# A change to a kernel

A Trainium2 kernel in Tile. Each change is traced through the code before it is run; then its result is given, and at the end why.

## The inputs

From the reference program:

~~~python
D_MODEL = 1024
BATCH = 1
SEQ = 256
DEPTH = 1
MEM_LEN = 256
CHUNK = 128
SG_GROUPS = 8
SG_GROUP_DIM = 64
SG_WIDTH = SG_GROUPS * SG_GROUP_DIM
MLA_HEADS = 8
MLA_NOPE = 64
MLA_ROPE = 32
MLA_V = 64
MLA_QK = MLA_NOPE + MLA_ROPE
MLA_Q_RANK = 384
MLA_KV_RANK = 256
MLA_WIDTH = MLA_HEADS * MLA_V
MEM_HEADS = 4
MEM_HEAD_DIM = 128
MEM_WIDTH = MEM_HEADS * MEM_HEAD_DIM
N_BRANCH = 3
D_FF = 2816
ROPE_BASE = 10000.0
EPS = 1e-6
Q_BLOCK = 128
NEG = -1e30
COL_U = 0
COL_V = COL_U + SG_WIDTH
COL_CQ = COL_V + SG_WIDTH
COL_CKV = COL_CQ + MLA_Q_RANK
COL_KR = COL_CKV + MLA_KV_RANK
COL_QM = COL_KR + MLA_ROPE
COL_GATE = COL_QM + MEM_WIDTH
IN_COLS = COL_GATE + N_BRANCH * D_MODEL
GRID_W = 64
CTX_LEN = 256
N_MIXERS = 2
CONV_WIDTH = 3
GLA_HEADS = 4
GLA_DK_TOT = D_MODEL // 2
GLA_DV_TOT = D_MODEL
GLA_DK = GLA_DK_TOT // GLA_HEADS
GLA_DV = GLA_DV_TOT // GLA_HEADS
GLA_GATE_RANK = 16
GLA_TAU = 16.0
GLA_CHUNK = 64
D_FF_2 = -(-8 * D_MODEL // (3 * 256)) * 256
N_ADA = 6
def setup_inputs(seed=0):
    out = dict(first_inputs(seed))
    for name, value in second_inputs(seed + 1).items():
        if name != "x":
            out[name + "_2"] = value
    return out
def setup_inputs(seed=0):
    import zlib
    import numpy as np
    out = dict(_drawn_inputs(seed))
    spreads = {}
    factors = {'b_gate': 8.0,
     'sg_ln_g': 28.644,
     'sg_ln_b': 64.0,
     'mla_cq_norm': 8.0,
     'mla_ckv_norm': 8.0,
     'mla_q_norm': 8.0,
     'mla_k_norm': 8.0,
     'mem_norm': 8.0,
     'mem_q_norm': 8.0,
     'mem_k_norm': 8.0,
     'ffn2_norm': 3.046,
     'ada_b_2': 3.959,
     'norm1_g_2': 5.463,
     'norm2_g_2': 64.0,
     'final_g_2': 7.825,
     'sg_b': 5.055}
    for name, (base, spread) in spreads.items():
        noise = np.random.default_rng([zlib.crc32(name.encode()), seed]).standard_normal(out[name].shape)
        drawn = base * np.exp(spread * noise) if base else spread * noise
        out[name] = __import__('jax').numpy.asarray(drawn.astype(out[name].dtype))
    for name, factor in factors.items():
        out[name] = (out[name] * factor).astype(out[name].dtype)
    return out
~~~

## The kernel

This version passes the check below. Parts that the changes do not touch are left out, as marked.

~~~python
from contextlib import ExitStack
import concourse.bass as bass
import concourse.tile as tile
from concourse import mybir
from concourse._compat import with_exitstack
from concourse.masks import make_identity
F32 = mybir.dt.float32
F32R = mybir.dt.float32r
I32 = mybir.dt.int32
AF = mybir.ActivationFunctionType
ALU = mybir.AluOpType
AX = mybir.AxisListType
PSUM = bass.MemoryType.PSUM
T = 256
D = 1024
KD = 8
FF = 2816
KF = 22
EPS = 1e-6
NEG = -1e30
H = 8
QK = 96
MH = 4
ROPE_INV = [
    1.0, 0.56234133, 0.31622776, 0.17782794, 0.1, 0.056234132, 0.031622775, 0.017782794,
    0.01, 0.0056234132, 0.0031622776, 0.0017782794, 0.001, 0.0005623413, 0.00031622776, 0.00017782794,
]
TWO_PI_PARTS = (6.28125, 0.00193023681640625, 5.066394805908203e-06, 3.968374073792802e-09)
_ROUND = 12582912.0
WARM = (9, 9)
class Unit:
    def __init__(self, weights, pe, before=None, uses=()):
        self.weights, self.pe, self.before, self.uses = weights, pe, before, uses
@with_exitstack
def block_kernel(ctx: ExitStack, tc: tile.TileContext, A: dict, out: bass.AP):
    nc = tc.nc
    act = nc.scalar.activation
    tt = nc.vector.tensor_tensor
    stt = nc.vector.scalar_tensor_tensor
    ts = nc.vector.tensor_scalar
    ptt = nc.gpsimd.tensor_tensor
    mm = nc.tensor.matmul
    ADD, SUB, MUL, MAX = ALU.add, ALU.subtract, ALU.mult, ALU.max
    ctx.enter_context(tc.manual_schedule())
    pers = ctx.enter_context(tc.tile_pool(name="pers", bufs=1))
    wp = ctx.enter_context(tc.tile_pool(name="wp", bufs=3))
    sm = ctx.enter_context(tc.tile_pool(name="sm", bufs=2))
    ps = ctx.enter_context(tc.tile_pool(name="ps", bufs=8, space=PSUM))
    def bank(shape):
        return ps.tile(shape, F32, tag="bank", name="bank")
    def small(n, tag, bufs=2):
        return sm.tile([128, n], F32, tag=tag, name=tag, bufs=bufs)
    M = (slice(0, 128), slice(128, 256))
    def wsrc(w, k0, k1, c0, c1):
        return w[128 * k0:128 * k1, c0:c1].rearrange("(k p) f -> p k f", p=128)
    class Weight:
        def __init__(self, src, a, b, gain=None):
            self.src, self.a, self.b, self.gain = src, a, b, gain
        def load(self):
            if self.src is None:
                return
            self.raw = wp.tile([128, self.a, self.b], F32, tag="raw", name="raw")
            nc.sync.dma_start(self.raw, self.src)
        def split(self):
            if self.src is None:
                return
            a = self.a
            self.hi = wp.tile([128, a, self.b], F32R, tag="whi", name="whi")
            self.lo = wp.tile([128, a, self.b], F32R, tag="wlo", name="wlo")
# ... lines 70 to 85 left out
    def mm3(o, sh, sl, mh, ml, start, stop):
        mm(o, sh, mh, start=start, stop=False)
        mm(o, sh, ml, start=False, stop=False)
        mm(o, sl, mh, start=False, stop=stop)
    def kouter(groups, mh, ml, n, ks=None):
        for k in (range(n) if ks is None else ks):
            for p, w, cs in groups:
                mm3(p, w.hi[:, k, cs], w.lo[:, k, cs], mh(k), ml(k), k == 0, k == n - 1)
    def tokmajor(p, sh, sl, w, t, k0, n, cs=slice(None)):
        s = slice(128 * t, 128 * t + 128)
        for k in range(k0, k0 + w.a):
            wh, wl = w.hi[:, k - k0, cs], w.lo[:, k - k0, cs]
            mm(p, sh(k)[:, s], wh, start=(k == 0), stop=False)
            mm(p, sh(k)[:, s], wl, start=False, stop=False)
            mm(p, sl(k)[:, s], wh, start=False, stop=(k == n - 1))
    sides = []
    state = {"split": 0, "load": 0, "real": 0}
    def side(g):
        sides.append(g)
        return g
    def wait(n):
        for _ in range(n):
            yield
    def step_sides():
        for g in list(sides):
            try:
                next(g)
            except StopIteration:
                sides.remove(g)
    def finish(g):
        for _ in g:
            pass
        if g in sides:
            sides.remove(g)
    def loads(n):
        while state["load"] < min(n, len(stream)):
            stream[state["load"]].load()
            state["load"] += 1
    def splits(limit):
        while state["split"] < len(stream):
            w = stream[state["split"]]
            real = isinstance(w, Weight)
            if real and state["real"] >= limit:
                return
            state["split"] += 1
            state["real"] += real
            yield from w.split()
            loads(state["split"] + 3)
    def plan(units):
        real = []
        for n, u in enumerate(units):
            stream.extend(u.weights)
            real.extend(w for w in u.weights if isinstance(w, Weight))
            for w in (*u.weights, *u.uses):
                w.until = n
            u.last = len(real)
        for n, u in enumerate(units):
            u.free = next((i for i, w in enumerate(real) if w.until > n), len(real))
    def run(units):
        for u in units:
# ... lines 146 to 150 left out
            for r in gen:
                if r is not None:
                    post = r
                else:
                    step_sides()
            jobs = [j for j in (splits(u.free + 3), post) if j is not None]
# ... lines 157 to 163 left out
    ident = pers.tile([128, 128], F32, name="ident")
    make_identity(nc, ident)
    ones = pers.tile([128, 128], F32, name="ones")
    nc.vector.memset(ones, 1.0)
    warm = small(1, "warm", 1)
    act(warm, ones[:, 0:1], AF.Silu)
    def rsqrt(dst, ssum, n, scale):
        a, h, t = small(n, "rq_a"), small(n, "rq_h"), small(n, "rq_t")
        i = sm.tile([128, n], I32, tag="rq_i", name="rq_i")
        ts(a, ssum, scale, EPS, op0=MUL, op1=ADD)
        ts(i, a.bitcast(I32), 1, None, op0=ALU.arith_shift_right)
        ts(h, a, -0.5, None, op0=MUL)
        ts(dst.bitcast(I32), i, -1, 0x5F3759DF, op0=MUL, op1=ADD)
        for _ in range(3):
            tt(t, dst, dst, op=MUL)
            tt(t, t, h, op=MUL)
            stt(dst, t, 1.5, dst, op0=ADD, op1=MUL)
    xT = pers.tile([128, KD, T], F32, name="xT")
    NX = T + 2
    X = {}
    def xparts():
        X["h"] = pers.tile([128, KD, NX], F32R, tag="xhi", name="xhi")
        X["l"] = pers.tile([128, KD, NX], F32R, tag="xlo", name="xlo")
    def parts_of(h, l, n=T):
        return (lambda k: h[:, k, 0:n]), (lambda k: l[:, k, 0:n])
    def feed(k, g):
        xk = xT[:, k, :]
        xh, xl = X["h"][:, k, 0:T], X["l"][:, k, 0:T]
        act(xh, xk, AF.Copy, scale=g)
        stt(xl, xk, g, xh.bitcast(F32), op0=MUL, op1=SUB)
        if k == 0:
            X["sq"] = sm.tile([128, T], F32, tag="sqacc", name="sqacc")
            act(X["sq"], xk, AF.Square)
        else:
            sq = sm.tile([128, T], F32, tag="sq", name="sq")
            act(sq, xk, AF.Square)
            ptt(X["sq"], X["sq"], sq, op=ADD)
    def norm_col():
        pc = bank([128, 2])
        for t in range(2):
            mm(pc[:, t:t + 1], X["sq"][:, 128 * t:128 * t + 128], ones[:, 0:1], start=True, stop=True)
        rc = small(2, "rcol")
        rsqrt(rc, pc, 2, 1.0 / D)
        X["rc"] = rc
        X["rw"] = []
        for t in range(2):
            rw = sm.tile([128, 128], F32, tag="rw", name="rw")
            ts(rw, ones, rc[:, t:t + 1], None, op0=MUL)
            X["rw"].append(rw)
    def norm_row(half=False):
        pb = bank([128, T])
        for t in range(2):
            mm(pb[:, 128 * t:128 * t + 128], X["rw"][t], ident, start=True, stop=True)
        X["rb"] = sm.tile([128, T], F32, tag="rb", name="rb", bufs=1)
        act(X["rb"], pb, AF.Copy)
        if half:
            X["rh"] = sm.tile([128, T], F32, tag="rh", name="rh", bufs=1)
            act(X["rh"], pb, AF.Copy, scale=0.5)
    def bc2(ap, n=2):
        return ap.unsqueeze(1).to_broadcast([128, n, T])
    prow = pers.tile([128, 128], F32, name="prow")
    prow2 = pers.tile([40, 128], F32, name="prow2")
    pcol = pers.tile([128, 128], F32, name="pcol")
    pcol2 = pers.tile([128, 40], F32, name="pcol2")
    silc = pers.tile([128, 8], F32, name="silc")
    COL = {}
    at = 0
    VECS = (("mix_norm", 8), ("mem_norm", 8), ("ffn2_norm", 8), ("norm1_g_2", 8), ("norm2_g_2", 8),
# ... lines 232 to 236 left out
    NROW = at
    def load_params():
        for name, n in VECS:
            src = A[name]
            if name == "sg_b":
                src = src[0]
            elif name == "conv_w_2":
                src = src[0].rearrange("t (n p) -> (t n) p", p=128)
            else:
                src = src[0].rearrange("(n p) -> n p", p=128)
            nc.gpsimd.dma_start(prow[COL[name]:COL[name] + n, :], src)
        nc.gpsimd.dma_start(prow2, A["ada_b_2"][0, 0:5120].rearrange("(n p) -> n p", p=128))
    def params():
        pt = bank([128, NROW])
        nc.tensor.transpose(pt, prow[:NROW, :], ident[:NROW, :NROW])
        nc.vector.tensor_copy(pcol[:, 0:NROW], pt)
        pt = bank([128, 40])
        nc.tensor.transpose(pt, prow2, ident[:40, :40])
        nc.vector.tensor_copy(pcol2, pt)
        act(silc, pcol[:, COL["c_2"]:COL["c_2"] + 8], AF.Silu)
    def col(name, i=0):
        return pcol[:, COL[name] + i:COL[name] + i + 1]
    adac = pers.tile([128, 40], F32, name="adac")
    ACC = {}
    class Ada:
        def __init__(self, c, k2):
            self.c, self.k2 = c, k2
        def load(self):
            self.raw = wp.tile([128, 2, 1024], F32, tag="raw", name="araw")
            nc.sync.dma_start(self.raw, wsrc(A["ada_w_2"][0], 2 * self.k2, 2 * self.k2 + 2,
                                             1024 * self.c, 1024 * self.c + 1024))
        def split(self):
            for j in range(2):
                k = 2 * self.k2 + j
                if k == 0:
                    if "done" in ACC:
                        finish(ACC["done"])
                    ACC["a"] = sm.tile([128, 1024], F32, tag="adacc", name="adacc", bufs=1)
                    ts(ACC["a"], self.raw[:, 0, :], silc[:, 0:1], None, op0=MUL)
                else:
                    stt(ACC["a"], self.raw[:, j, :], silc[:, k:k + 1], ACC["a"], op0=MUL, op1=ADD)
                yield
            if self.k2 == 3:
                ACC["done"] = side(self.done())
        def done(self):
            for _ in range(4):
                yield
            acc = ACC["a"]
            if self.c < 5:
                pc = bank([128, 8])
                for j in range(8):
                    mm(pc[:, j:j + 1], acc[:, 128 * j:128 * j + 128], ones[:, 0:1], start=True, stop=True)
                tt(adac[:, 8 * self.c:8 * self.c + 8], pc, pcol2[:, 8 * self.c:8 * self.c + 8], op=ADD)
            else:
                for j in range(2):
                    pb = bank([128, 512])
                    mm(pb, ones, acc[:, 512 * j:512 * j + 512], start=True, stop=True)
                    g2 = ACC["g2b"][:, 512 * j:512 * j + 512]
                    tt(g2, pb, g2, op=ADD)
    g1p = pers.tile([128, 8], F32, name="g1p")
    g2p = pers.tile([128, 8], F32, name="g2p")
    stage = {}
    def open_pool(name, bufs):
        stage[name] = tc.tile_pool(name=name, bufs=bufs)
        return stage[name].__enter__()
    def close_pool(*names):
        for name in names:
            stage.pop(name).__exit__(None, None, None)
    H_ = {}
    def swiglu_post(pg, pu, i, n):
        rr = bc2(X["rb"], n)
        gr = H_["tmp"].tile([128, 2, T], F32, tag="gr", name="gr")[:, 0:n, :]
        tt(gr, pg, rr, op=MUL)
        act(gr, gr, AF.Silu)
        yield
        tt(gr, gr, pu, op=MUL)
        hh, hl = H_["hh"][:, i:i + n, :], H_["hl"][:, i:i + n, :]
        act(hh, gr, AF.Copy)
        yield
        tt(hl, gr, hh.bitcast(F32), op=SUB)
    def open_hid(n):
        def f():
            H_["tmp"] = open_pool("tmp" + n, 2)
            hid = H_["pool"] = open_pool("hid" + n, 1)
            H_["hh"] = hid.tile([128, KF, T], F32R, name="hh")
            H_["hl"] = hid.tile([128, KF, T], F32R, name="hl")
        return f
    def ffn_up_units(w, n, first=None):
        us = []
        banks = {}
        def wt(j):
            return [Weight(wsrc(w, 0, 8, c0 + 256 * j, c0 + 256 * j + 256), 8, 256) for c0 in (0, FF)]
        def pe0(*ws):
            b = [[bank([128, T]) for m in range(2)] for _ in ws]
            banks[0] = b
            kouter([(b[q][m], ws[q], M[m]) for q in range(2) for m in range(2)], *parts_of(X["h"], X["l"]), KD)
            yield
        def post0(pg, pu):
            norm_row(True)
            for m in range(2):
                yield from swiglu_post(banks[0][0][m].unsqueeze(1), banks[0][1][m].unsqueeze(1), m, 1)
            yield from swiglu_post(pg, pu, 2, 2)
        def pe(j, q):
            def f(wt_):
                p = bank([128, 2, T])
                banks[j, q] = p
                for m in range(2):
                    kouter([(p[:, m, :], wt_, M[m])], *parts_of(X["h"], X["l"]), KD)
                    if m == 0:
                        yield
                if j == 1 and q == 0:
                    norm_col()
                elif q == 1:
                    pg = banks.pop((j, 0))
                    yield post0(pg, p) if j == 1 else swiglu_post(pg, p, 2 * j, 2)
            return f
        us.append(first(banks) if first else Unit(wt(0), pe0, before=open_hid(n)))
        for j in range(1, KF // 2):
            for q, wq in enumerate(wt(j)):
                us.append(Unit([wq], pe(j, q)))
        return us
    def ffn_down_units(w, gain, before=None):
        us = []
        banks = {}
        def pe(mp, k0, k1):
            def f(wt_):
                if k0 == 0:
                    banks[mp] = [bank([128, T]) for _ in range(2)]
                hh, hl = H_["hh"], H_["hl"]
                for m in range(2):
                    for k in range(k0, k1):
                        mm3(banks[mp][m], wt_.hi[:, k - k0, M[m]], wt_.lo[:, k - k0, M[m]],
                            hh[:, k, :], hl[:, k, :], k == 0, k == KF - 1)
                    if m == 0:
                        yield
                if k1 == KF:
                    yield post(mp)
            return f
        def post(mp):
            for m in range(2):
                i = 2 * mp + m
                y = H_["tmp"].tile([128, T], F32, tag="y", name="y")
                tt(y, banks[mp][m], X["rh"], op=MUL)
                tt(xT[:, i, :], xT[:, i, :], y, op=ADD)
                feed(i, gain(i))
                yield
        for mp in range(4):
            for k0, k1 in ((0, 8), (8, 16), (16, KF)):
                us.append(Unit([Weight(wsrc(w, k0, k1, 256 * mp, 256 * mp + 256), k1 - k0, 256)], pe(mp, k0, k1),
                               before=before if mp == 0 and k0 == 0 else None))
        return us
    mkT = pers.tile([128, MH, T], F32, name="mkT")
    mv = pers.tile([128, 2, 512], F32, name="mv")
    MEM = {}
    class MemRows:
        def load(self):
            MEM["raw"] = wp.tile([128, 2, D], F32, tag="raw", name="m_tm")
            nc.sync.dma_start(MEM["raw"], A["mem"][0].rearrange("(t p) f -> p t f", p=128))
        def split(self):
            MEM["side"] = side(mem_prep())
            yield
    def mem_prep():
        for _ in range(4):
# ... lines 400 to 402 left out
        mh = mp.tile([128, KD, T], F32R, name="mh")
        ml = mp.tile([128, KD, T], F32R, name="ml")
        MEM["h"], MEM["l"] = mh, ml
        sh = small(4, "msh", 1)
        for q in range(4):
            px = bank([128, 2, T])
            for j in range(2):
                k = 2 * q + j
                for t in range(2):
                    nc.tensor.transpose(px[:, j, 128 * t:128 * t + 128], raw[:, t, 128 * k:128 * k + 128], ident)
            for j in range(2):
                k = 2 * q + j
                act(mh[:, k, :], px[:, j, :], AF.Copy, scale=col("mem_norm", k))
                stt(ml[:, k, :], px[:, j, :], col("mem_norm", k), mh[:, k, :].bitcast(F32), op0=MUL, op1=SUB)
            junk = H_["tmp"].tile([128, 512], F32, tag="gr", name="junk")
            t, c = q // 2, q % 2
            act(junk, raw[:, t, 512 * c:512 * c + 512], AF.Square, accum_out=sh[:, q:q + 1])
            yield
        ss = small(2, "mss")
        s4 = sh.rearrange("p (t c) -> p t c", c=2)
        tt(ss, s4[:, :, 0], s4[:, :, 1], op=ADD)
        MEM["r"] = small(2, "mrm", 1)
        rsqrt(MEM["r"], ss, 2, 1.0 / D)
    def mem_units():
# ... lines 427 to 429 left out
        def pe(c, k0):
            def f(wt_):
                if k0 == 0:
                    if c == 0:
                        finish(MEM["side"])
                    banks[c] = [bank([128, 512]) for _ in range(2)]
                for t in range(2):
                    tokmajor(banks[c][t], lambda k: MEM["h"][:, k, :], lambda k: MEM["l"][:, k, :], wt_, t, k0, KD)
                    if t == 0:
                        yield
                if k0 == 4:
                    yield post(c)
            return f
        def post(c):
# ... lines 444 to 451 left out
            for t in range(2):
                sq = H_["tmp"].tile([128, MH, 128], F32, tag="gr", name="sqk")
# ... lines 454 to 458 left out
            for t in range(2):
                ts(hr[:, 4 * t:4 * t + 4], hr[:, 4 * t:4 * t + 4], rm[:, t:t + 1], None, op0=MUL)
                z = H_["tmp"].tile([128, MH, 128], F32, tag="gr", name="kn")
# ... lines 462 to 466 left out
        def kT_side(kn):
            for _ in range(4):
                yield
            for t in range(2):
                px = bank([128, MH, 128])
                for h in range(MH):
                    nc.tensor.transpose(px[:, h, :], kn[t][:, h, :], ident)
                act(mkT[:, :, 128 * t:128 * t + 128], px, AF.Copy, scale=col("mem_k_norm"))
# ... lines 475 to 478 left out
    MC = {}
    def mix_consts():
        yield
        pos_i = pers.tile([128, 2], I32, name="pos_i")
        nc.gpsimd.dma_start(pos_i, A["positions"].rearrange("o (t p) -> p (o t)", p=128))
        inv = pers.tile([128, 16], F32, name="inv")
        for j in range(16):
            nc.gpsimd.memset(inv[:, j:j + 1], ROPE_INV[j])
        for n, key in (("mla_q_norm", "qg"), ("mla_k_norm", "kg")):
            MC[key] = pers.tile([128, QK], F32, name=key)
            nc.gpsimd.dma_start(MC[key], A[n][0:1, :].to_broadcast([128, QK]))
        mask = MC["mask"] = pers.tile([128, T], F32, name="mask")
        nc.gpsimd.memset(mask, 0.0)
        nc.gpsimd.affine_select(mask[:, 128:T], mask[:, 128:T], pattern=[[-1, 128]], compare_op=ALU.is_ge,
                                fill=NEG, base=0, channel_multiplier=1)
        yield
        yield
        posf = small(2, "posf", 1)
        nc.vector.tensor_copy(posf, pos_i)
        ang = small(32, "ang", 1).rearrange("p (t j) -> p t j", j=16)
        for t in range(2):
            ts(ang[:, t, :], inv, posf[:, t:t + 1], None, op0=MUL)
        turns = small(32, "turns", 1).rearrange("p (t j) -> p t j", j=16)
        ts(turns, ang, 0.15915494309189535, _ROUND, op0=MUL, op1=ADD)
        ts(turns, turns, -_ROUND, None, op0=ADD)
        for part in TWO_PI_PARTS:
            stt(ang, turns, -part, ang, op0=MUL, op1=ADD)
        ts(ang, ang, 3.1415925, -3.1415925, op0=ALU.min, op1=MAX)
        yield
        sin = MC["sin"] = pers.tile([128, 2, 16], F32, name="sin")
        cos = MC["cos"] = pers.tile([128, 2, 16], F32, name="cos")
        act(sin, ang, AF.Sin)
        act(cos, ang, AF.Sin, scale=0.5)
        tt(cos, cos, cos, op=MUL)
        ts(cos, cos, -2.0, 1.0, op0=MUL, op1=ADD)
    def mix_units():
        us = []
        win = A["w_in"][0]
        B = {}
        G = {}
        def w3(shape, dt=F32, name="w3"):
            return B["mx"].tile(shape, dt, tag="w3", name=name, bufs=8)
        def w2(shape, name="w2"):
            return B["mx"].tile(shape, F32, tag="w2", name=name, bufs=6)
        def y4(shape, dt=F32R, name="y4"):
            return B["mx"].tile(shape, dt, tag="y4", name=name, bufs=4)
        def begin():
            B["mx"] = open_pool("mx", 1)
# ... lines 527 to 542 left out
        def lr_post():
# ... lines 544 to 546 left out
            kr = B["kr"] = B["mx"].tile([128, 2, 32], F32, name="kr")
# ... lines 548 to 565 left out
        def lr_T():
            yield from wait(4)
            z = B["lrz"]
            for q, (key, n) in enumerate((("cq", 3), ("ck", 2))):
# ... lines 570 to 579 left out
        def headchain(zs, g, key, after=()):
            hs, hr = small(16, "hs16"), small(16, "hr16")
            for t in range(2):
                sq = w3([128, H, QK], name="sq")
                ptt(sq, zs[t], zs[t], op=MUL)
                yield from wait(2)
                nc.vector.tensor_reduce(hs[:, 8 * t:8 * t + 8], sq, axis=AX.X, op=ADD)
            yield
            rsqrt(hr, hs, 16, 1.0 / QK)
            dst = B[key] = B["mx"].tile([QK, H, T], F32, name=key)
# ... lines 590 to 595 left out
            for t in range(2):
# ... lines 597 to 606 left out
                tt(x2, r[:, 2], r[:, 3], op=ADD)
                yield from wait(3)
                for hp in range(2):
                    px = bank([QK, 4, 128])
# ... lines 611 to 614 left out
        def uq_pe(w0, w1):
            ws = (w0, w1)
            B["uq"] = {}
            for t in range(2):
                for c in range(2):
                    p = B["uq"][t, c] = bank([128, 4, QK])
                    tokmajor(p.rearrange("p h d -> p (h d)"), lambda k: B["cqh"][:, k, :], lambda k: B["cql"][:, k, :],
                             ws[c], t, 0, 3)
                yield
            yield uq_post()
        def uq_post():
            zs = []
            for t in range(2):
                z = w3([128, H, QK], name="qz")
                for c in range(2):
                    act(z[:, 4 * c:4 * c + 4, :], B["uq"][t, c], AF.Copy)
                zs.append(z)
                yield
            B["qside"] = side(headchain(zs, MC["qg"], "qT"))
        def ukv_pe(w):
            B["ukv"] = {}
            for t in range(2):
                for c in range(2):
                    p = B["ukv"][t, c] = bank([128, 4, 128])
                    tokmajor(p.rearrange("p h d -> p (h d)"), lambda k: B["ckh"][:, k, :], lambda k: B["ckl"][:, k, :],
                             w, t, 0, 2, slice(512 * c, 512 * c + 512))
                yield
            yield ukv_post()
        def ukv_post():
            zs = []
            vb = B["vb"] = B["mx"].tile([128, 2, H, 64], F32, name="vb")
# ... lines 646 to 672 left out
        def mq_T(zs):
            yield from wait(4)
            mqT = B["mqT"] = B["mx"].tile([128, MH, T], F32, name="mqT")
            for t in range(2):
                px = bank([128, MH, 128])
                for h in range(MH):
                    nc.tensor.transpose(px[:, h, :], zs[t][:, h, :], ident)
                act(mqT[:, :, 128 * t:128 * t + 128], px, AF.Copy, scale=col("mem_q_norm"))
                yield
        def to_parts(y, yh, yl, t):
            px = bank([128, 4, 128])
            for j in range(4):
                nc.tensor.transpose(px[:, j, :], y[:, 128 * j:128 * j + 128], ident)
            s = slice(128 * t, 128 * t + 128)
            act(yh[:, :, s], px, AF.Copy)
            tt(yl[:, :, s], px, yh[:, :, s].bitcast(F32), op=SUB)
        def v_post():
            uv = B["uv"] = B["mx"].tile([128, 4, 512], F32, tag="m8", name="uv")
            for t in range(2):
                act(uv[:, 2 + t, :], B["v"][t], AF.Gelu, scale=X["rc"][:, t:t + 1])
                yield
            B["sg"] = side(sg_side())
        def u_post():
            for t in range(2):
                act(B["uv"][:, t, :], B["u"][t], AF.Gelu, scale=X["rc"][:, t:t + 1])
                yield
            B["udone"] = True
        def sg_side():
# ... lines 701 to 724 left out
            for t in range(2):
# ... lines 726 to 728 left out
                ptt(vt, vt, lnw[1], op=ADD)
            yield from wait(4)
            for q in range(2):
                px = bank([128, 4, 128])
# ... lines 733 to 749 left out
            for t in range(2):
                ptt(mts[t], mts[t], uv[:, t, :], op=MUL)
            yield from wait(3)
            for t in range(2):
                to_parts(mts[t], yh, yl, t)
                yield
        def gate_unit(b, mp, sig=()):
            def f(wt_):
                p = bank([128, 2, T])
                for m in range(2):
                    kouter([(p[:, m, :], wt_, M[m])], *parts_of(X["h"], X["l"]), KD)
                    if m == 0:
                        yield
                yield post(p)
            def post(p):
                g = G[b, mp] = w3([128, 2, T], name="gate")
                tt(g, p, bc2(X["rb"]), op=MUL)
                yield
                for bb in sig:
                    yield from sigmoids(bb)
            c0 = 2208 + 1024 * b + 256 * mp
            us.append(Unit([Weight(wsrc(win, 0, 8, c0, c0 + 256), 8, 256)], f))
        def sigmoids(b):
            for mp in range(4):
                for m in range(2):
                    act(G[b, mp][:, m, :], G[b, mp][:, m, :], AF.Sigmoid, bias=col("b_gate", 8 * b + 2 * mp + m))
                yield
        def branch_units(b, wname, ykey, need, post2=None, before=None):
            def pe(hf):
                def f(wt_):
                    yh, yl = B[ykey]
                    if hf == 0 and b == 0:
                        B["merged"] = B["mx"].tile([128, KD, T], F32, tag="m8", name="merged")
# ... lines 783 to 822 left out
        def softmax2(e):
            ef = e.rearrange("p h k -> p (h k)")
            px = bank([128, 4, 128])
            for j in range(4):
                nc.tensor.transpose(px[:, j, :], ef[:, 128 * j:128 * j + 128], ident)
            eT = w2([128, 4, 128], "eT")
            act(eT, px, AF.Copy)
            return eT
        def attention(lag=2):
# ... lines 832 to 837 left out
            E, ET, S, O = {}, {}, {}, {}
# ... lines 839 to 887 left out
        def start_attention():
            finish(B["mqside"])
            B["att"] = side(attention())
# ... lines 891 to 913 left out
        def pre_c():
            finish(B["att"])
# ... lines 916 to 918 left out
        def before_c():
            old()
            for b in (2, 1):
                for _ in sigmoids(b):
                    pass
        us[nb].before = before_c
        def merged_parts(mp):
            ks = slice(2 * mp, 2 * mp + 2)
            md = B["merged"][:, ks, :]
            h, l = w3([128, 2, T], F32R, "mh"), w3([128, 2, T], F32R, "ml")
            act(h, md, AF.Copy)
            tt(l, md, h.bitcast(F32), op=SUB)
            O_[mp] = (h, l)
        O_ = {}
# ... lines 933 to 948 left out
        def wo_post(mp, b):
            for m in range(len(b)):
                i = 2 * mp + m
                tt(xT[:, i, :], xT[:, i, :], b[m], op=ADD)
                feed(i, col("ffn2_norm", i))
                yield
# ... lines 955 to 958 left out
    def shift_cols(s0):
        xh, xl = X["h"], X["l"]
        for p in (xh, xl):
            nc.vector.memset(p[:, :, T:NX].bitcast(F32), 0.0)
        sh = adac[:, s0:s0 + 8].unsqueeze(2)
        nc.vector.tensor_copy(xh[:, :, T:T + 1], sh)
        tt(xl[:, :, T:T + 1], sh, xh[:, :, T:T + 1].bitcast(F32), op=SUB)
    def conv_units():
        us = []
        B = {}
# ... lines 969 to 972 left out
            def f(*wts):
                for a, b_ in zip(ws, wts):
                    pass
                if q == 0:
                    loc[i] = [bank([128, NX]) for _ in range(3)]
                p = loc[i]
                hl = parts_of(X["h"], X["l"], NX)
                cs = M[i % 2]
                kouter([(p[q], ws[q], cs)], *hl, KD)
                if q == 2:
                    yield post(i)
            return f
        def first(*ws):
            loc[0] = [bank([128, NX]) for _ in range(3)]
            kouter([(loc[0][q], ws[q], M[0]) for q in range(3)], *parts_of(X["h"], X["l"], NX), KD)
            norm_col()
            yield
        def begin():
            B["tmp"] = open_pool("cvt", 2)
            cv = open_pool("cv", 1)
            B["yh"] = cv.tile([128, KD, T], F32R, name="cyh")
            B["yl"] = cv.tile([128, KD, T], F32R, name="cyl")
        def post(i):
# ... lines 996 to 998 left out
            bb = tmp.tile([128, 3], F32, tag="bb", name="bb")
            for q in range(3):
                act(bb[:, q:q + 1], p[q][:, T:T + 1], AF.Copy)
            t1 = tmp.tile([128, T], F32, tag="t1", name="t1")
            t2 = tmp.tile([128, T], F32, tag="t2", name="t2")
            t3 = tmp.tile([128, T], F32, tag="t3", name="t3")
            cvv = tmp.tile([128, 4, 64], F32, tag="cvv", name="cvv")
# ... lines 1006 to 1023 left out
        def post0():
            norm_row()
            yield from post(0)
# ... lines 1027 to 1037 left out
                        def pe_first(*a, pe1=pe1):
                            for r in pe1(*a):
                                yield r
                            yield post0()
                        u.pe = pe_first
                    us.append(u)
        def out_first(*ws):
            xparts()
            shift_cols(24)
            b = [bank([128, T]) for _ in range(4)]
            kouter([(b[m], ws[m // 2], M[m % 2]) for m in range(4)], *parts_of(B["yh"], B["yl"]), KD)
            yield out_post(b, 0)
        def out_pe(mp):
            def f(wt_):
                b = [bank([128, T]) for _ in range(2)]
                for m in range(2):
                    kouter([(b[m], wt_, M[m])], *parts_of(B["yh"], B["yl"]), KD)
                    if m == 0:
                        yield
                yield out_post(b, 2 * mp)
            return f
        def out_post(b, i0):
            for m, p in enumerate(b):
                i = i0 + m
                stt(xT[:, i, :], p, adac[:, 16 + i:17 + i], xT[:, i, :], op0=MUL, op1=ADD)
                feed(i, g2p[:, i:i + 1])
                yield
# ... lines 1065 to 1070 left out
    def last_units():
# ... lines 1072 to 1074 left out
        def begin():
            F3["tmp"] = open_pool("tmp3", 2)
            hid = open_pool("hid3", 1)
            for n, sh, dt in (("hh", [128, KF, T], F32R), ("hl", [128, KF, T], F32R), ("x4", [128, 2, D], F32),
                              ("fgb", [128, D], F32), ("g2b", [128, D], F32), ("part", [128, 2], F32),
                              ("root", [128, 2], F32)):
                F3[n] = hid.tile(sh, dt, name="f3" + n)
            ACC["g2b"] = F3["g2b"]
            nc.gpsimd.dma_start(F3["fgb"], A["final_g_2"].unsqueeze(0).to_broadcast([128, D]))
            nc.gpsimd.dma_start(F3["g2b"], A["ada_b_2"][0:1, 5120:6144].to_broadcast([128, D]))
        def post(i):
            pg, pu = loc.pop(i)
            tmp, rb = F3["tmp"], X["rb"]
            bb = tmp.tile([128, 2], F32, tag="bb", name="bb")
            act(bb[:, 0:1], pg[:, T:T + 1], AF.Copy)
            act(bb[:, 1:2], pu[:, T:T + 1], AF.Copy)
            gr = tmp.tile([128, T], F32, tag="gr", name="gr")
            ur = tmp.tile([128, T], F32, tag="ur", name="ur")
# ... lines 1093 to 1101 left out
        def first(*ws):
            b = [[bank([128, NX]) for _ in range(2)] for m in range(2)]
            loc[0], loc[1] = b
            kouter([(b[m][q], ws[q], M[m]) for m in range(2) for q in range(2)], *parts_of(X["h"], X["l"], NX), KD)
            norm_col()
            yield
        def tile_unit(i, q, wq):
            def f(*_):
                if q == 0:
                    loc[i] = [bank([128, NX]) for _ in range(2)]
                kouter([(loc[i][q], wq, M[i % 2])], *parts_of(X["h"], X["l"], NX), KD)
                if i == 2 and q == 1:
                    yield post0()
                elif q == 1:
                    yield post(i)
            return f
        def post0():
            norm_row()
            yield from post(0)
            yield from post(1)
            yield from post(2)
        for j in range(KF // 2):
            ws = [Weight(wsrc(w, 0, 8, c0 + 256 * j, c0 + 256 * j + 256), 8, 256) for c0 in (0, FF)]
# ... lines 1125 to 1127 left out
            for m in range(2):
                for q in range(2):
                    us.append(Unit([ws[q]] if m == 0 else [], tile_unit(2 * j + m, q, ws[q]), uses=[ws[q]]))
        def x4_side():
            for q in range(4):
                yield
                t, hf = q // 2, q % 2
                px = bank([128, 4, 128])
                for n in range(4):
                    nc.tensor.transpose(px[:, n, :], xT[:, 4 * hf + n, 128 * t:128 * t + 128], ident)
                act(F3["x4"][:, t, 512 * hf:512 * hf + 512], px.rearrange("p a b -> p (a b)"), AF.Copy)
                yield
        us[12].before = lambda: side(x4_side())
        wd = A["ffn_w_out_2"][0]
        pd = {}
        CH = ((0, 512), (512, 768), (768, 1024))
        ss = small(6, "fss", 1).rearrange("p (t c) -> p t c", c=3)
        def down(ci, k0, k1):
            def f(wt_):
                c0, c1 = CH[ci]
                if k0 == 0:
                    pd[ci] = [bank([128, c1 - c0]) for _ in range(2)]
                for t in range(2):
                    tokmajor(pd[ci][t], lambda k: F3["hh"][:, k, :], lambda k: F3["hl"][:, k, :], wt_, t, k0, KF)
                    if t == 0:
                        yield
                if k1 == KF:
                    yield dpost(ci)
            return f
        def down_last(t, ws):
            def f(*_):
                c0, c1 = CH[-1]
                if ws[0][0] == 0:
                    pd[t, 2] = bank([128, c1 - c0])
                for k0, w in ws:
                    tokmajor(pd[t, 2], lambda k: F3["hh"][:, k, :], lambda k: F3["hl"][:, k, :], w, t, k0, KF)
                    yield
                if ws[-1][0] + ws[-1][1].a == KF:
                    yield finale(t)
            return f
        def dpost_t(p, t, ci):
            c0, c1 = CH[ci]
            xs = F3["x4"][:, t, c0:c1]
            y = F3["tmp"].tile([128, 512], F32, tag="yf", name="yf")[:, 0:c1 - c0]
            tt(y, p, F3["g2b"][:, c0:c1], op=MUL)
            tt(xs, xs, y, op=ADD)
            act(y, xs, AF.Square, accum_out=ss[:, t, ci:ci + 1])
            tt(xs, xs, F3["fgb"][:, c0:c1], op=MUL)
        def dpost(ci):
            for t in range(2):
                dpost_t(pd[ci][t], t, ci)
                yield
            if ci == 1:
                tt(F3["part"], ss[:, :, 0], ss[:, :, 1], op=ADD)
                ts(F3["part"], F3["part"], 1.0 / D, EPS, op0=MUL, op1=ADD)
                act(F3["root"], F3["part"], AF.Sqrt)
        def finale(t):
            part, root = F3["part"][:, t:t + 1], F3["root"][:, t:t + 1]
            dpost_t(pd[t, 2], t, 2)
            s = ss[:, t, 2:3]
            act(root, s, AF.Sqrt, scale=1.0 / D, bias=part)
            v, y = small(1, "fv"), small(1, "fy")
            ts(v, s, 1.0 / D, part, op0=MUL, op1=ADD)
            nc.vector.reciprocal(y, root)
            stt(v, y, v, y, op0=MUL, op1=MUL)
            ts(v, v, -0.5, 1.5, op0=MUL, op1=ADD)
            tt(y, y, v, op=MUL)
            for c0, c1, q in ((0, 320, nc.scalar), (320, 672, nc.sync), (672, 1024, nc.sync)):
                xs = F3["x4"][:, t, c0:c1]
                if q is nc.scalar:
                    act(xs, xs, AF.Copy, scale=y)
                else:
                    ts(xs, xs, y, None, op0=MUL)
                q.dma_start(out[0, 128 * t:128 * t + 128, c0:c1], xs)
            yield
        for ci, (c0, c1) in enumerate(CH):
            st = 4 if c1 - c0 == 512 else 8
            ws = [(k0, Weight(wsrc(wd, k0, min(k0 + st, KF), c0, c1), min(st, KF - k0), c1 - c0))
                  for k0 in range(0, KF, st)]
# ... lines 1207 to 1212 left out
    frow = pers.tile([8, 128], F32, name="frow")
    fcol = pers.tile([128, 8], F32, name="fcol")
    def first_unit(banks):
        w = A["ffn1_w_gu"][0]
        ws = [Weight(None, 8, 256) for _ in range(2)]
        def before():
            open_hid("1")()
            xin = open_pool("xin", 1)
            x_tm = xin.tile([128, 2, D], F32, name="x_tm")
            xparts()
            for wt_ in ws:
                wt_.raw = wp.tile([128, 8, 256], F32, tag="raw", name="raw")
                wt_.hi = wp.tile([128, 8, 256], F32R, tag="whi", name="whi")
                wt_.lo = wp.tile([128, 8, 256], F32R, tag="wlo", name="wlo")
            first = [(x_tm[:, :, 0:256], A["x"][0, :, 0:256].rearrange("(t p) f -> p t f", p=128)),
                     (frow, A["ffn1_norm"][0].rearrange("(n p) -> n p", p=128))]
            for q in range(4):
                if q > 0:
                    cs = slice(256 * q, 256 * q + 256)
                    first.append((x_tm[:, :, cs], A["x"][0, :, cs].rearrange("(t p) f -> p t f", p=128)))
                for wt_, c0 in zip(ws, (0, FF)):
                    first.append((wt_.raw[:, 2 * q:2 * q + 2, :], wsrc(w, 2 * q, 2 * q + 2, c0, c0 + 256)))
            for n, (dst, src) in enumerate(first):
                (nc.sync, nc.scalar)[n % 2].dma_start(dst, src)
            loads(3)
            wu = xin.tile([128, T], F32R, name="wu")
            nc.vector.memset(wu.bitcast(F32), 0.0)
            pw = bank([128, T])
            def keep_warm(n):
                for _ in range(n):
                    mm(pw, wu[:, 0:128], wu, start=True, stop=True)
            keep_warm(WARM[0])
            pt = bank([128, 8])
            nc.tensor.transpose(pt, frow, ident[:8, :8])
            nc.vector.tensor_copy(fcol, pt)
            px = {}
            def tr(q):
                for j in range(2):
                    k = 2 * q + j
                    px[k] = bank([128, T])
                    for t in range(2):
                        nc.tensor.transpose(px[k][:, 128 * t:128 * t + 128], x_tm[:, t, 128 * k:128 * k + 128], ident)
            tr(0)
            keep_warm(WARM[1])
            b = [[bank([128, T]) for m in range(2)] for _ in ws]
            banks[0] = b
            def part(q, i):
                ks = slice(2 * q, 2 * q + 2)
                act(ws[i].hi[:, ks, :], ws[i].raw[:, ks, :], AF.Copy)
                tt(ws[i].lo[:, ks, :], ws[i].raw[:, ks, :], ws[i].hi[:, ks, :].bitcast(F32), op=SUB)
            def xpart(q):
                for j in range(2):
                    k = 2 * q + j
                    xh = X["h"][:, k, 0:T]
                    act(xh, px[k], AF.Copy, scale=fcol[:, k:k + 1])
                    stt(X["l"][:, k, 0:T], px[k], fcol[:, k:k + 1], xh.bitcast(F32), op0=MUL, op1=SUB)
            def squares(q):
                for k in (2 * q, 2 * q + 1):
                    act(xT[:, k, :], px[k], AF.Copy)
                    if k == 0:
                        sq = X["sq"] = sm.tile([128, T], F32, tag="sqacc", name="sqacc")
                    else:
                        sq = sm.tile([128, T], F32, tag="sq", name="sq")
                    ptt(sq, xT[:, k, :], xT[:, k, :], op=MUL)
                    if k > 0:
                        ptt(X["sq"], X["sq"], sq, op=ADD)
            for q in range(4):
                part(q, 0)
                xpart(q)
                for i in range(2):
                    if i == 1:
                        part(q, 1)
                        squares(q)
                        if q < 3:
                            tr(q + 1)
                    kouter([(b[i][m], ws[i], M[m]) for m in range(2)], *parts_of(X["h"], X["l"]), KD,
                           (2 * q, 2 * q + 1))
            close_pool("xin")
            load_params()
        def pe(*_):
            yield
        return Unit(ws, pe, before=before)
    up1 = ffn_up_units(A["ffn1_w_gu"][0], "1", first_unit)
    mem = mem_units()
    dn1 = ffn_down_units(A["ffn1_w_down"][0], lambda i: col("mix_norm", i), before=xparts)
    mix = mix_units()
    up2 = ffn_up_units(A["ffn2_w_gu"][0], "2")
    dn2 = ffn_down_units(A["ffn2_w_down"][0], lambda i: g1p[:, i:i + 1])
    cnv = conv_units()
    fin = last_units()
    up1[7].before = lambda: (params(), side(mix_consts()))
    up1[-6].weights.append(MemRows())
    slots = [up1[n] for n in (12, 14, 16, 18, 20)] + [mem[1]] + dn1[0::2]
    slots += up2[2:18:2]
    for n, u in enumerate(slots):
        u.weights.append(Ada(n // 4, n % 4))
    for k2 in range(4):
        fin[4 * k2 + 8].weights.append(Ada(5, k2))
    def dn2_begin():
        xparts()
        stt(g1p, adac[:, 8:16], 1.0, pcol[:, COL["norm1_g_2"]:COL["norm1_g_2"] + 8], op0=ADD, op1=MUL)
        shift_cols(0)
    dn2[0].before = dn2_begin
    mix_begin = mix[0].before
    mix[0].before = lambda: (close_pool("hid1", "tmp1"), mix_begin())
    up2_begin = up2[0].before
    def to_up2():
        close_pool("mx")
        up2_begin()
    up2[0].before = to_up2
    cnv_begin = cnv[0].before
    cnv[0].before = lambda: (close_pool("hid2", "tmp2"), cnv_begin())
    cout = cnv[-3].pe
    def g2p_first(*ws):
        stt(g2p, adac[:, 32:40], 1.0, pcol[:, COL["norm2_g_2"]:COL["norm2_g_2"] + 8], op0=ADD, op1=MUL)
        yield from cout(*ws)
    cnv[-3].pe = g2p_first
    fin_begin = fin[0].before
    fin[0].before = lambda: (close_pool("cv", "cvt"), fin_begin())
    units = up1 + mem + dn1 + mix + up2 + dn2 + cnv + fin
    plan(units)
    run(units)
    close_pool("hid3", "tmp3")
_INS = [
    "x", "mem", "positions", "ffn1_norm", "ffn1_w_gu", "ffn1_w_down", "mix_norm", "w_in", "b_gate",
    "sg_ln_g", "sg_ln_b", "sg_w", "sg_b", "mla_cq_norm", "mla_w_uq", "mla_ckv_norm", "mla_w_ukv",
    "mla_q_norm", "mla_k_norm", "mem_norm", "mem_w_kv", "mem_q_norm", "mem_k_norm", "w_branch_a",
# ... lines 1340 to 1343 left out
def kernel(**inputs):
    import numpy as _np
    import concourse.bacc as _bacc
    import concourse.tile as _tile
    from concourse import mybir as _mybir
    from concourse.bass_utils import run_bass_kernel_spmd as _run
    nc = _bacc.Bacc("TRN2", target_bir_lowering=False, num_devices=1)
    arrays, aps = {}, {}
    for name in _INS:
        a = _np.ascontiguousarray(inputs[name])
        arrays["in_" + name] = a
        aps[name] = nc.dram_tensor("in_" + name, a.shape, _mybir.dt.from_np(a.dtype), kind="ExternalInput").ap()
    out = nc.dram_tensor("out_0", (1, T, D), F32, kind="ExternalOutput").ap()
# ... lines 1357 to 1361 left out
~~~

## The check

Each version is built for the chip and then run in the instruction-level simulator with its race detector on. The run must end, and the outputs must be finite and agree with the reference within bounds. A version can fail by a data race, a semaphore race, a deadlock, NaN or inf, wrong values, a read of memory that it has not written, or a refusal by the build. The simulator fills memory that was never written with NaN and refuses most reads of bytes that still belong to an earlier tile. Tile gives a tile its slot at its first write; tiles of one tag take their slots in the order in which the code first writes them, while other ready work may be reordered; a deadlock over slots is found when the kernel is built. The race detector takes semaphore waits and drains, with what follows from them, as order. Queue order serves between TensorE's matmuls and transposes, except in the row-tile case below; on another engine it does not order a compute instruction's write after an earlier compute instruction's read, whatever the distance. It also counts as data races, when nothing orders them, two engines on one PSUM bank and 32-partition quadrant, reads included; two matmuls from different row tiles of one tiling mode into one bank and quadrant; and two Pool instructions in which different Q7 cores both read or both write the same 16 partitions, the cores being counted from each operand's start partition. A wait on an engine's compute instruction covers its earlier compute instructions. Most reads of SBUF or PSUM bytes last written under another tensor's name are refused, padding included.

## Change 1, to the kernel above

~~~diff
--- before.py
+++ after.py
@@ -27,7 +27,7 @@
 ]
 TWO_PI_PARTS = (6.28125, 0.00193023681640625, 5.066394805908203e-06, 3.968374073792802e-09)
 _ROUND = 12582912.0
-WARM = (9, 9)
+WARM = (9, 8)
 class Unit:
     def __init__(self, weights, pe, before=None, uses=()):
         self.weights, self.pe, self.before, self.uses = weights, pe, before, uses
@@ -277,16 +277,18 @@
                     stt(ACC["a"], self.raw[:, j, :], silc[:, k:k + 1], ACC["a"], op0=MUL, op1=ADD)
                 yield
             if self.k2 == 3:
-                ACC["done"] = side(self.done())
-        def done(self):
-            for _ in range(4):
-                yield
-            acc = ACC["a"]
+                ACC["done"] = side(self.done(ACC["a"]))
+        def done(self, acc):
+            yield from wait(8)
             if self.c < 5:
-                pc = bank([128, 8])
-                for j in range(8):
-                    mm(pc[:, j:j + 1], acc[:, 128 * j:128 * j + 128], ones[:, 0:1], start=True, stop=True)
-                tt(adac[:, 8 * self.c:8 * self.c + 8], pc, pcol2[:, 8 * self.c:8 * self.c + 8], op=ADD)
+                part = small(8, "adp")
+                for q in range(2):
+                    px = bank([128, 4, 128])
+                    for j in range(4):
+                        nc.tensor.transpose(px[:, j, :], acc[:, 512 * q + 128 * j:512 * q + 128 * j + 128], ident)
+                    nc.vector.tensor_reduce(part[:, 4 * q:4 * q + 4], px, axis=AX.X, op=ADD)
+                    yield
+                tt(adac[:, 8 * self.c:8 * self.c + 8], part, pcol2[:, 8 * self.c:8 * self.c + 8], op=ADD)
             else:
                 for j in range(2):
                     pb = bank([128, 512])
@@ -1233,7 +1235,7 @@
                 for wt_, c0 in zip(ws, (0, FF)):
                     first.append((wt_.raw[:, 2 * q:2 * q + 2, :], wsrc(w, 2 * q, 2 * q + 2, c0, c0 + 256)))
             for n, (dst, src) in enumerate(first):
-                (nc.sync, nc.scalar)[n % 2].dma_start(dst, src)
+                (nc.scalar if n == 1 else nc.sync).dma_start(dst, src)
             loads(3)
             wu = xin.tile([128, T], F32R, name="wu")
             nc.vector.memset(wu.bitcast(F32), 0.0)
@@ -1279,12 +1281,12 @@
             for q in range(4):
                 part(q, 0)
                 xpart(q)
+                if q < 3:
+                    tr(q + 1)
                 for i in range(2):
                     if i == 1:
                         part(q, 1)
                         squares(q)
-                        if q < 3:
-                            tr(q + 1)
                     kouter([(b[i][m], ws[i], M[m]) for m in range(2)], *parts_of(X["h"], X["l"]), KD,
                            (2 * q, 2 * q + 1))
             close_pool("xin")
@@ -1302,8 +1304,8 @@
     fin = last_units()
     up1[7].before = lambda: (params(), side(mix_consts()))
     up1[-6].weights.append(MemRows())
-    slots = [up1[n] for n in (12, 14, 16, 18, 20)] + [mem[1]] + dn1[0::2]
-    slots += up2[2:18:2]
+    slots = [up1[n] for n in (9, 11, 13, 15, 20)] + [mem[1], mem[3], dn1[1]] + dn1[5::2]
+    slots += up2[2:9:2] + up2[13:20:2]
     for n, u in enumerate(slots):
         u.weights.append(Ada(n // 4, n % 4))
     for k2 in range(4):
~~~

### Trace

1. The hunks, in order.
 - `WARM` goes from (9, 9) to (9, 8): one matmul fewer into `pw`.
 - `Ada.split` passes `ACC["a"]` to `done(acc)`. `done` waits 8 side steps instead of 4. For c < 5 the eight `ones` matmuls into a [128, 8] bank become two rounds of four transposes into a [128, 4, 128] bank. Each round is followed by a VectorE reduce into `part` (tag `adp`, bufs 2), and one add then goes into `adac`.
 - The first DMAs: only n == 1 (`frow`) goes on `nc.scalar`, the rest on `nc.sync`.
 - `tr(q + 1)` moves ahead of the `i` loop, before `squares(q)`.
 - `slots`: the Ada units move to up1[9, 11, 13, 15, 20], mem[1], mem[3], dn1[1], dn1[5::2], up2[2:9:2] and up2[13:20:2].

2. `WARM`. `keep_warm(8)` writes `pw` with start=True, and nothing reads `pw`. `wu` is memset first. A lower count changes only time.

3. `done(acc)`, operands. `acc` is [128, 1024] F32 in tag `adacc`, bufs=1. The slices are 512q+128j: q=0, j=0 gives 0:128, and q=1, j=3 gives 896:1024, so all are in range. A transpose of 128x128 fp32 against `ident` is the form already used on `raw`. [128, 4, 128] fp32 is 2048 bytes, one bank. The reduce has one PSUM input, gives [128, 4], and writes SBUF: legal on VectorE. Result check: transposed column block j holds acc[p, 128j+f] at partition f, free p. The sum over p is the column sum for feature 128j+f, the same as matmul(acc block, ones). The values agree.

4. `done`, lifetime. Can the next chunk overwrite `adacc` while the side is still waiting 8 steps? At k == 0 of the next chunk `finish(ACC["done"])` drains the generator before the new `adacc` tile is made and written. With bufs=1 the new tile waits for the old one's readers, which are by then issued. `part` is written over 0:4 and 4:8 before the add reads it. This closes.

5. DMA queues. The sources and destinations are unchanged and each destination is distinct. Tile puts the waits on the readers, so the queue change affects timing alone. `frow` still has its only load.

6. `tr(q+1)` and the eight banks. First-write order: pw, pt, px0, px1, b (4 banks) = 8. `tr(1)` is now issued after `xpart(0)` and before `squares(0)`; it needs two slots. Is a slot held by px0/px1 demanded before `squares(0)` reads them? pw and pt have no pending later use, so px2 and px3 fit there. `tr(2)` comes after `xpart(1)`, before `squares(1)`; px0 and px1 had their last reader in `squares(0)`, one trip earlier. `tr(3)` needs the px2/px3 slots, whose last reader is in `squares(1)`, also already issued. At q=3 there is no `tr`. No cycle arises.

7. Slot count. 5 + 1 + 1 + 1 = 8. dn1 has 4 x 3 = 12 units, so dn1[5::2] = 5, 7, 9, 11 gives 4, for 12 in all. up2[2:9:2] = 2, 4, 6, 8 makes 16, and up2[13:20:2] = 13, 15, 17, 19 makes 20. n//4 runs from 0 to 4, as needed. up1 has 1 + 10*2 = 21 units, so index 20 exists. mem's unit list is left out; c in 0, 1 and k0 in 0, 4 suggest four units.

8. When is each Ada split issued? `Ada.split` reads `silc`: `ts(ACC["a"], self.raw[:, 0, :], silc[:, 0:1], ...)`. The printed writer is `params()`: `act(silc, pcol[...], AF.Silu)`, called from `up1[7].before`. Does the first Ada, now at up1[9], split after that?
 - `plan`: up1[0] has two Weights (src None, still Weight instances), real indices 0 and 1. up1[n] for n ≥ 1 has real index n+1.
 - `u.free` for unit n is the first real index whose `until` > n. Unit 0: 2. Unit 1: 3. Unit n: n+2.
 - `run` builds `splits(u.free + 3)`, limit n+5. Unit 0 takes the real count to 5, through index 4 = up1[3]. In general it goes through index n+4 = up1[n+3].
 - `splits` returns only at `if real and state["real"] >= limit`. An Ada is not real, so one placed straight after the last permitted Weight is taken too.

9. Unit 6 by hand. free = 8, limit = 11. On entry, the count after unit 5 is 10 (through up1[8]). The next stream item is up1[9]'s Weight: real and 10 < 11, so it is split and the count becomes 11. The next is Ada(0, 0), appended to up1[9].weights: real is False, so `yield from w.split()` runs. Its j=0 has k=0: `ACC["a"]` is made and `ts` reads `silc[:, 0:1]`. Then j=1 reads `silc[:, 1:2]`. The next item, up1[10]'s Weight, is real with 11 >= 11, and the generator returns.

10. Is `params()` issued by then? It hangs on unit 7's `before`, so it belongs to the following trip of `for u in units`. In the old list the first Ada sat on up1[12]: unit 9's trip has limit 14, through index 13 = up1[12], two units after `params()`. Now the same sum gives unit 6, one unit before. The lines that drain `jobs` (157 to 163) are left out. `splits` and `post` are placed there as generators to be stepped, and the limit of free + 3 matches the three `whi`/`wlo` slots. If they are drained within the trip, the read precedes every write of `silc`.

11. Could another write serve? `silc` is a `pers` tile of its own name with no memset. `load_params` fills only `prow` and `prow2`. Tile derives dependencies from what was already traced, so a later write of `silc` becomes a write after this read and cannot feed it. The read finds bytes never written.

12. The remaining places. The second Ada, at up1[11], splits in unit 8, after `params()`. The last Ada of `slots` is on up2[19], split around unit 16 of up2, and its `done` writes adac 32:40, needed only in `g2p_first`. `dn2_begin` reads adac 0:16, from chunks 0 and 1, long finished. `MemRows` stays on up1[15], and Ada(0, 3) now follows it in the same weights list; both load into tag `raw` in stream order. No further fault appears.

13. Weighing. The arithmetic of `done`, the banks and the slot count hold. The one fault is the move of Ada(0, 0) from up1[12] to up1[9]: it crosses the three-unit split lookahead relative to `up1[7].before`. It is fixed by code order, not by a schedule, and is met early. The forecast is a read of `silc` before any write. The residual doubt is the unprinted draining loop in `run`.

Verdict before the run: it reads memory that it has not written, or goes out of bounds (chance of passing: 6 in 100).

### Result

The version read memory that it had not written, or went out of bounds.

~~~text
RuntimeError: Attempt to read data for sbuf tensor silc_83 (id: 14) accessed memory that's uninitialized
~~~

## Trying a fix

Steps 8 to 11 of the trace already found this fault. The message's `silc_83` is the tile `silc`: Ada(0, 0), moved to `up1[9]`, reads it in unit 6's trip, while `params()` writes it only at `up1[7].before`. The repair has to issue `params()` by unit 6, keeping the new `slots`.

~~~diff
--- before.py
+++ after.py
@@ -1303,5 +1303,6 @@
     cnv = conv_units()
     fin = last_units()
-    up1[7].before = lambda: (params(), side(mix_consts()))
+    up1[6].before = params
+    up1[7].before = lambda: side(mix_consts())
     up1[-6].weights.append(MemRows())
     slots = [up1[n] for n in (9, 11, 13, 15, 20)] + [mem[1], mem[3], dn1[1]] + dn1[5::2]
~~~

`load_params()` is issued in unit 0, and `params()` then writes `silc` before unit 6's limit of 11 admits Ada(0, 0). Unit 6 holds one gate bank and takes one for itself, so the two short-lived `pt` banks fit in eight. `mix_consts` keeps its start. Likely remaining risks are the unprinted order in `run` and a fault after the first read of `silc`; the failing version had already been built, which speaks against a slot deadlock. Chance of passing: 88 in 100.

The patched version passed the check.

The run confirms that issuing `params()` from `up1[6].before` ends the uninitialized read and that the bank count holds; the patched version was not run on a chip. The patch cures the fault and keeps every hunk of the change, none of which was tested alone. It gives up no line of it. That the `Ada` splits within unit 6's trip, after `before`, rests on left-out lines of `run`, so it is likely only. No other printed place needs mending.

## Why change 1 failed

The deciding rule comes from the code and the message: a read issued before its only writer gets no dependency on that writer. Before the change distance protected these lines, since `up1[12]` was reached in trip 9, two trips after `params()`. A chip would be harmed too (not run): chunk 0's first terms would be scaled by whatever the bytes held, and they reach `adac[:, 0:8]`, which `shift_cols(0)` uses.

The trace in hindsight. Steps 8 to 10 decided it, and the recount agrees. Two slips. Step 6 gives the first-write order as "pw, pt, px0, px1, b (4 banks) = 8", but in the changed code `tr(1)` writes `px[2]` and `px[3]` before `kouter` first writes any bank of `b`. The last two banks of `b` are then the ones that need slots given back by `pw` and `pt`, and the eight slots still suffice. Step 8 says "`splits` returns only at `if real and state["real"] >= limit`", but it also ends when `while state["split"] < len(stream)` fails; this changes nothing at trip 6.

Step 10 rested on the left-out draining loop of `run`. The error and the passing repair make it likely that the splits are drained within the trip. Step 7 guessed four `mem` units, and the build got past `mem[3]`. The patched version passes with the other hunks in place, so what the bank, `done` and queue steps conclude stands in the simulator.

To carry over. When work is moved earlier in a list that is processed ahead of its unit, compute the trip in which the lookahead issues it, and check that every tile it reads has its writer issued in an earlier trip or earlier in the same one.
